# A change to a kernel

A Trainium2 kernel in raw Bass. Each change is traced through the code before it is run; then its result is given, and at the end why.

## The inputs

From the reference program:

~~~python
D_MODEL = 1024
BATCH = 1
SEQ = 512
DEPTH = 2
HEAD_DIM = 64
BLOCK = 128
DIFF_HEADS = 6
DIFF_QK_DIM = HEAD_DIM // 2
DIFF_V_DIM = HEAD_DIM
DIFF_WIDTH = DIFF_HEADS * DIFF_V_DIM
GMLP_GROUPS = 4
GMLP_GROUP_DIM = 64
GMLP_WIDTH = GMLP_GROUPS * GMLP_GROUP_DIM
CHUNK = 128
SWA_HEADS = 6
SWA_KV_HEADS = 2
SWA_GROUP = SWA_HEADS // SWA_KV_HEADS
SWA_WIDTH = SWA_HEADS * HEAD_DIM
WINDOW = 128
MIX_WIDTH = DIFF_WIDTH + GMLP_WIDTH + SWA_WIDTH
IN_SIZES = (DIFF_HEADS * 2 * DIFF_QK_DIM, DIFF_HEADS * 2 * DIFF_QK_DIM, DIFF_WIDTH,
            GMLP_WIDTH, GMLP_WIDTH,
            SWA_WIDTH, SWA_KV_HEADS * HEAD_DIM, SWA_KV_HEADS * HEAD_DIM)
IN_WIDTH = 384 + 384 + 384 + 256 + 256 + 384 + 128 + 128
D_FF = ((-(-8 * D_MODEL // 3) + 255) // 256) * 256
PLE_DIM = 256
N_ATTN_HEADS = DIFF_HEADS + SWA_HEADS
ALIBI_MAX_EXP = 8.0
EPS = 1e-6
NEG_INF = -1e30
RET_HEADS = 4
RET_DK = 128
RET_DV = 128
RET_CHUNK = 128
RET_THETA = 10000.0
DIL_HEADS = 8
DIL_DH = 64
def setup_inputs(seed=0):
    out = dict(first_inputs(seed))
    for name, value in second_inputs(seed + 1).items():
        if name != "x":
            out[name + "_2"] = value
    return out
def setup_inputs(seed=0):
    import zlib
    import numpy as np
    out = dict(_drawn_inputs(seed))
    spreads = {}
    factors = {'lam_q2': 6.723,
     'gmlp_ln_b': 4.587,
     'swa_sinks': 5.18,
     'g_ple_gate': 3.877,
     'ffn_pre_norm_2': 4.539,
     'gla_b_a_2': 5.654,
     'ffn_post_norm_2': 4.741}
    for name, (base, spread) in spreads.items():
        noise = np.random.default_rng([zlib.crc32(name.encode()), seed]).standard_normal(out[name].shape)
        drawn = base * np.exp(spread * noise) if base else spread * noise
        out[name] = __import__('jax').numpy.asarray(drawn.astype(out[name].dtype))
    for name, factor in factors.items():
        out[name] = (out[name] * factor).astype(out[name].dtype)
    return out
~~~

## The kernel

This version passes the check below. Parts that the changes do not touch are left out, as marked.

~~~python
import math
from contextlib import ExitStack
import numpy as np
import concourse.bass as bass
from concourse import mybir
F32 = mybir.dt.float32
F32R = mybir.dt.float32r
I32 = mybir.dt.int32
ACT = mybir.ActivationFunctionType
ALU = mybir.AluOpType
AX = mybir.AxisListType
P = 128
D = 1024
S = 512
KT = D // P
TB = S // P
EPS = 1e-6
NEG = -1e30
FT = 2816 // P
LAYERS = 2
RING = 4
# ... lines 22 to 28 left out
STAT, BCAST = 0, 1
LIN = (2, 3, 4, 5)
BACK = (2, 0, 3, 4, 5, 1, 6, 7)
# ... lines 32 to 39 stand in the diff
    s = np.exp2(-8.0 * k / 12)
    return s[6:], s[:6]
# ... lines 42 to 52 stand in the diff
class Linear:
    def __init__(self, n, u0, e0, m0, moving):
        self.n, self.u0, self.e0, self.m0, self.moving = n, u0, e0, m0, moving
def plan():
    u, e, m, out = 0, len(LIN), 0, {}
    for name, n, banks, moving in linears():
# ... lines 59 to 62 left out
    at, n = {}, 0
# ... lines 64 to 70 left out
        at[name] = n
# ... lines 72 to 77 left out
def program(nc, x_in, p_in, weights, cols_in, gmlp_in, dist_in, ident_in, rotary_in,
            ret_dil_in, gla_in, wa2_in, y_out):
    lin, UNITS = plan()
    col_at, NCOL = column_layout()
    with ExitStack() as ctx:
        def sb(name, shape, dt=F32):
            return ctx.enter_context(nc.sbuf_tensor(name, shape, dt))
        def sem(name):
            return ctx.enter_context(nc.semaphore(name))
        x = sb("x", [P, KT, S])
        mvh = sb("mvh", [P, KT, S], F32R)
        mvl = sb("mvl", [P, KT, S], F32R)
        big = sb("big", [P, 28, S])
# ... lines 91 to 98 left out
        ones = sb("ones", [P, P])
        rstd_b = sb("rstd_b", [P, S])
        diag = sb("diag", [P, TB, P])
        small = sb("small", [P, 320])
        g1, u1, s1 = scr[:, 0:2, :], scr[:, 2:4, :], scr[:, 4:6, :]
        sq = scr[:, 6:10, :]
# ... lines 105 to 124 left out
        var4, rstd4, neg_half = small[:, 128:132], small[:, 132:136], small[:, 136:137]
# ... lines 126 to 129 left out
        banks = [ctx.enter_context(nc.psum_tensor(f"bank{i}", [P, 512], F32)) for i in range(8)]
        x_loaded, p_loaded = [sem(f"x_loaded{i}") for i in range(4)], sem("p_loaded")
        cols_loaded = sem("cols_loaded")
        tables, consts = sem("tables"), sem("consts")
# ... lines 134 to 140 stand in the diff
        mv_hi, mv_lo = sem("mv_hi"), sem("mv_lo")
        x_ready = sem("x_ready")
        y_ready = sem("y_ready")
        ones_set = sem("ones_set")
        dve_chain, act_chain = sem("dve_chain"), sem("act_chain")
        sq_ready, sq_used, sums_done = sem("sq_ready"), sem("sq_used"), sem("sums_done")
        var_ready, rstd_done, bcast_done = sem("var_ready"), sem("rstd_done"), sem("bcast_done")
        y_scaled, y_taken = sem("y_scaled"), sem("y_taken")
# ... lines 149 to 151 left out
        gate_sig, z_ready = sem("gate_sig"), sem("z_ready")
# ... lines 153 to 180 left out
        def ge(eng, s, v):
            if not isinstance(v, int) or v > 0:
                eng.wait_ge(s, v)
# ... lines 184 to 214 left out
        def col(name, k=0, n=1):
            return cols[:, col_at[name] + k:col_at[name] + k + n]
# ... lines 217 to 291 left out
        B_DENSE = 13
# ... lines 293 to 320 left out
        NORM = {}
# ... lines 322 to 324 left out
        for l in range(LAYERS):
            for n in ("b_pre_in", "b_mix_in", "b_post_in"):
                NORM[f"{n}{l}"] = len(NORM)
        NORM["final"] = len(NORM)
# ... lines 329 to 343 stand in the diff
                        f"b_post_in{l}": f"b_mix{l}"})
        XIN = {k: XR[v] for k, v in XIN.items()}
# ... lines 346 to 379 left out
        def _(pool):
# ... lines 381 to 385 left out
            def splits(until):
                u0 = done[0]
                turns = (until - u0) // RING
                if turns:
                    with pool.Fori(0, turns) as t:
                        for j in range(RING):
                            split(t * RING + u0 + j, (u0 + j) % RING)
                for u in range(u0 + turns * RING, until):
                    split(u, u % RING)
                done[0] = until
# ... lines 396 to 448 left out
            def retention_units():
# ... lines 450 to 462 left out
                for h in range(RET_H):
                    at = slice(4 * h, 4 * h + 4)
                    pool.wait_ge(ret_var, h + 1)
# ... lines 466 to 494 stand in the diff
                    add_squares("a_in0", 2, 4)
                    splits(4)
                    add_squares("a_in0", 4, KT)
                    root("a_in0")
# ... lines 499 to 509 stand in the diff
                add_squares(f"a_ffn_out{l}", 0, KT - 1)
# ... lines 511 to 514 left out
                add_squares(gate, 2, 4)
# ... lines 516 to 526 stand in the diff
                up_to(name)
# ... lines 528 to 531 left out
        def _(act):
            chain = Chain(act, act_chain)
            def weight_hi(slot, loads):
                act.wait_ge(w_loaded[slot], loads)
                nc.scalar.activation(w_hi[:, slot, :], w_raw[:, slot, :], ACT.Copy).then_inc(w_hi_ready, 1)
            def after_unit(L, t, s):
                act.wait_ge(unit_done, t * RING + L.u0 + s + 1)
                loads = (L.u0 + s + RING) // RING + 1
                weight_hi((L.u0 + s) % RING, t * 16 + 16 * loads)
            def plain_units(L, beside=None):
# ... lines 542 to 544 left out
                unit_loop(act, 8, lambda t, s: after_unit(L, t, s))
# ... lines 546 to 554 stand in the diff
                    act.wait_ge(unit_done, up.u0 + n // 4 + 1)
                else:
                    act.wait_ge(ple_done, 6 * l + 3 * (n // 4) + n % 4 + 1)
                nc.scalar.activation(big[:, n, :], banks[LIN[n % 4]][:, :], ACT.Copy).then_inc(e_taken, 1)
            def moving_from_x(name, gain):
                L = lin[name]
                gate = name.startswith("a_gate")
                after_ffn = DOWN_BEFORE.get(name)
                if after_ffn is None:
                    ge(act, unit_done, L.u0 - 2 if gate else L.u0)
                for k in range(KT):
                    if gate and 1 <= k <= 4:
                        take_e(int(name[-1]), k + 3)
                    if gate and k in (1, 5):
                        after_unit(lin[f"a_ple_up{name[-1]}"], 0, k // 5)
                    if after_ffn and k == 3:
                        after_unit(lin[after_ffn], 0, FT - 1)
                    if name in XIN:
                        act.wait_ge(x_ready, XIN[name] + k + 1)
# ... lines 574 to 582 stand in the diff
                    after_unit(L, t, s)
                    if s % 2 == 0:
                        act.wait_ge(bank_free, t * RING + L.e0 + s + 1)
                        ring = (s // 2) % 2
                        nc.scalar.activation(s1[:, ring, :], g1[:, ring, :], ACT.Silu).then_inc(silu_done, 1)
# ... lines 588 to 788 left out
            def gla():
# ... lines 790 to 796 left out
                emit_gated(2 * LAYERS + TB + TB - 1, 0, 8, TB - 1)
# ... lines 798 to 804 stand in the diff
                for s in range(9):
# ... lines 806 to 811 left out
                for n in range(SLOTS):
# ... lines 813 to 828 stand in the diff
                act.wait_ge(p_lo, l + 1)
                for n in range(8):
                    if n < 7:
# ... lines 832 to 854 stand in the diff
                else:
# ... lines 856 to 873 left out
                ffn_in(f"b_post_in{l}")
# ... lines 875 to 895 stand in the diff
            def enter(name, gain, update=None):
                L = lin[name]
                for k in range(KT + 1):
                    if update is not None and k < KT:
                        update(k)
                    if k:
                        dve.wait_ge(mv_hi, L.m0 + k)
                        nc.vector.scalar_tensor_tensor(out=mvl[:, k - 1, :], in0=x[:, k - 1, :],
# ... lines 904 to 929 stand in the diff
                        dve.wait_ge(out_done, 7 * ffn_no(name) + k + 1)
                    else:
                        dve.wait_ge(unit_done, lin[name].u0 + FT)
                    nc.vector.scalar_tensor_tensor(out=x[:, k, :], in0=banks[BACK[k]][:, :], scalar=0.5,
                                                   in1=x[:, k, :], op0=ALU.mult, op1=ALU.add).then_inc(x_ready, 1)
                return update
            def add_mix(L):
                def update(k):
                    dve.wait_ge(unit_done, L.u0 + k + 1)
                    nc.vector.tensor_tensor(x[:, k, :], banks[BACK[k]][:, :], x[:, k, :],
                                            ALU.add).then_inc(x_ready, 1)
# ... lines 941 to 1318 left out
            def gla(m0):
# ... lines 1320 to 1345 left out
                gated_low(TB - 1, m0, scr[:, 8:10, :])
# ... lines 1347 to 1355 stand in the diff
                        lam(l)
                    evacuate(l, s)
                for n in range(SLOTS):
# ... lines 1359 to 1371 stand in the diff
                dve.wait_ge(y_taken, 8 * (l + 1))
# ... lines 1373 to 1391 stand in the diff
                if l == 0:
                    rstd_ready("b_mix_in0")
                    nc.vector.tensor_copy(rstd_b[:, :], banks[BCAST][:, :]).then_inc(rstd_spread, 1)
# ... lines 1395 to 1408 left out
                update = add_down(f"b_post_out{l}")
# ... lines 1410 to 1412 left out
            for k in range(KT):
                nc.vector.scalar_tensor_tensor(out=y[:, k, :], in0=x[:, k, :], scalar=col("final", k),
                                               in1=banks[BCAST][:, :], op0=ALU.mult,
# ... lines 1416 to 1426 stand in the diff
                def body(t, s):
                    slot = (L.u0 + s) % RING
                    pe.wait_ge(w_lo_ready, t * RING + L.u0 + s + 1)
                    bank = banks[BACK[s] if name in back else LIN[s % 4]]
                    if name not in back:
                        pe.wait_ge(bank_free, t * RING + L.e0 + s - 3)
                    for k in range(8):
# ... lines 1434 to 1471 stand in the diff
                        pe.wait_ge(w_lo_ready, L.u0 + k + 1)
                        pe.wait_ge(bank_free, L.e0 + k - 3)
                        if name.startswith("a_gate"):
                            pe.wait_ge(e_taken, 8 * int(name[-1]) + 5 + k)
                        for i in range(k + 1):
                            of_x(k, i)
# ... lines 1478 to 1484 stand in the diff
                    if j == 2:
                        spread(name)
                if L.n == 2 * FT:
                    rest(L, body, RING, 1)
                    s = L.n - 1
                    pe.wait_ge(w_lo_ready, L.u0 + s + 1)
                    pe.wait_ge(bank_free, L.e0 + s - 3)
                    for i in range(KT):
                        k = (hidden_slot(name) + i) % KT
                        last = three(banks[LIN[s % 4]], (L.u0 + s) % RING, k, k, i == 0, i == KT - 1)
                        if i == 3:
# ... lines 1496 to 1507 stand in the diff
                    body(0, i)
                turns = (L.n - tail - done - head) // RING
# ... lines 1510 to 1513 left out
            def from_cat(name):
                L, body = wide(name)
                pe.wait_ge(mv_lo, L.m0 + L.moving)
# ... lines 1517 to 1816 left out
            def partial(l, i, k0, k1):
                out = lin[f"a_out{l}"]
                if k0 == 0:
                    pe.wait_ge(w_lo_ready, out.u0 + i + 1)
                    if i < 2:
                        pe.wait_ge(bank_free, lin[f"a_in{l}"].e0 + 17 + i)
                for k in range(k0, k1):
                    if i == 0 and k < 5:
                        pe.wait_ge(mv_lo, moved(l, ("d0", "d1", "d2", "g0", "g1")[k]) + 1)
                    last = three(banks[BACK_A[i]], (out.u0 + i) % RING, k, k, k == 0, k == KT - 1)
                if k1 == KT:
                    last.then_inc(unit_done, 1)
            def attention_tail(l):
# ... lines 1830 to 1840 left out
                pe.wait_ge(mv_lo, moved(l, "w2") + 1)
                transpose_out(w_block(l, TB - 1), [banks[MISC]], 3, onorm[:, 1:2, :])
                partial(l, 3, 0, 5)
# ... lines 1844 to 1851 stand in the diff
                    last = nc.tensor.transpose(dst[m // 4][:, (m % 4) * P:(m % 4 + 1) * P],
# ... lines 1853 to 1865 left out
            def values_beside(l, s):
                if s in (7, 8):
                    pe.wait_ge(bank_free, lin[f"a_in{l}"].e0 + s)
                    transpose_value(f"a{l}", s - 7, banks[4 + s - 7])
# ... lines 1870 to 1907 left out
            def gla():
                pe.wait_ge(kt_copied, GLA_H)
                pe.wait_ge(gsc_masked, GLA_H)
                for b in range(TB + 1):
# ... lines 1912 to 1939 left out
                    if b:
                        r = b - 1
                        transpose_out(GLA_BLOCK0 + r, [banks[4 + 2 * (r % 2)], banks[5 + 2 * (r % 2)]], 8,
# ... lines 1943 to 1957 stand in the diff
                sum_squares(f"a_ffn_out{l}")
                ple_tile(l, 3)
                pe.wait_ge(y_taken, 8 * l + BACK.index(BCAST) + 1)
# ... lines 1961 to 1971 stand in the diff
                    for n in range(DIL_GROUPS + RET_SLOTS):
# ... lines 1973 to 1977 left out
                else:
                    from_x("b_mix_in1", beside_gla)
                    pe.wait_ge(bank_free, lin["b_mix_in1"].e0 + lin["b_mix_in1"].n)
# ... lines 1981 to 2027 left out
    at, n = column_layout()
# ... lines 2029 to 2107 left out
~~~

## The check

Each version is built for the chip and then run in the instruction-level simulator with its race detector on. The run must end, and the outputs must be finite and agree with the reference within bounds. A version can fail by a data race, a semaphore race, a deadlock, NaN or inf, wrong values, a read of memory that it has not written, or a refusal by the build. The simulator fills memory that was never written with NaN and refuses most reads of bytes that still belong to an earlier tile.

## Change 1, to the kernel above

~~~diff
--- before.py
+++ after.py
@@ -32,8 +32,10 @@
 SCORE = (0, 1, 6, 7)
 OUT, MISC = 5, 7
 OUT_B, MISC_B = 7, 1
-BACK_A = (2, 3, 0, 1, 4, 5, 6, 7)
+BACK_A = (2, 3, 0, 1, 4, 5, 6, 7, 2, 3, 4)
 A_TILES = tuple(range(9)) + (11, 12, 13, 14, 15, 16, 17, 9, 10)
+HALF = (slice(0, S // 2), slice(S // 2, S))
+SPLIT_FROM = 5
 B_TILES = tuple(range(24, 28)) + tuple(range(16, 24)) + tuple(range(16))
 def slopes():
     k = np.arange(1, 13, dtype=np.float32)
@@ -42,11 +44,11 @@
 def linears():
     out = []
     for l in range(LAYERS):
-        out += [(f"a_in{l}", 18, 18, 8), (f"a_out{l}", 8, 0, 9), (f"a_ffn_in{l}", 2 * FT, 2 * FT, 8),
-                (f"a_ffn_out{l}", FT, 0, FT), (f"a_ple_up{l}", 2, 0, 0), (f"a_gate{l}", 8, 8, 8)]
+        out += [(f"a_in{l}", 18, 18, 16 if l else 8), (f"a_out{l}", 8, 0, 9), (f"a_ffn_in{l}", 2 * FT, 2 * FT, 16),
+                (f"a_ffn_out{l}", FT, 0, FT), (f"a_ple_up{l}", 2, 0, 0), (f"a_gate{l}", 8, 11, 8)]
     for l in range(LAYERS):
         n, cat = ((28, 8), (25, 4))[l]
-        out += [(f"b_pre_in{l}", 2 * FT, 2 * FT, 8), (f"b_pre_out{l}", FT, 0, FT),
+        out += [(f"b_pre_in{l}", 2 * FT, 2 * FT, 8 if l else 16), (f"b_pre_out{l}", FT, 0, FT),
                 (f"b_mix_in{l}", n, n, 8), (f"b_mix_out{l}", 8, 0, cat),
                 (f"b_post_in{l}", 2 * FT, 2 * FT, 8), (f"b_post_out{l}", FT, 0, FT)]
     return out
@@ -134,7 +136,7 @@
         out_stored = sem("out_stored")
         w_loaded = [sem(f"w_loaded{i}") for i in range(RING)]
         w_hi_ready, w_lo_ready = sem("w_hi_ready"), sem("w_lo_ready")
-        unit_done = sem("unit_done")
+        unit_done, half_done = sem("unit_done"), sem("half_done")
         mv_free = sem("mv_free")
         out_done = sem("out_done")
         bank_free = sem("bank_free")
@@ -329,15 +331,39 @@
         DIRECT = {"final": 5}
         for l in range(LAYERS):
             DIRECT.update({f"a_out{l}": KT - 1, f"a_ffn_out{l}": KT - 1, f"a_ple{l}": KT - 1})
-        SUMS, n_sums = {}, 0
+        SPLIT_POST = [f"{n}{l}" for l in range(LAYERS) for n in ("a_out", "a_ple")]
+        SPLIT_PRE = ["a_ffn_in0", "a_in1", "a_ffn_in1", "b_pre_in0"]
+        SQUARES, SQ, STEP, SUMS, n_sq, n_step, n_sums = {}, {}, {}, {}, 0, 0, 0
         for n in NORM:
+            if n in SPLIT_POST:
+                parts = [(k, None) for k in range(SPLIT_FROM)] + [(k, h) for h in (0, 1) for k in range(SPLIT_FROM, KT)]
+            elif n in SPLIT_PRE:
+                parts = [(k, h) for h in (0, 1) for k in range(KT)]
+            else:
+                parts = [(k, None) for k in range(KT)]
+            SQUARES[n], SQ[n], STEP[n] = parts, n_sq, n_step
+            n_sq += len(parts)
+            n_step += 2 if n in SPLIT_POST else 1
             if n not in DIRECT:
                 n_sums += 1
             SUMS[n] = n_sums
-        XR = {}
+        def part(half):
+            return slice(0, S) if half is None else HALF[half]
+        def blocks(half):
+            return range(TB) if half is None else range(2 * half, 2 * half + 2)
+        def sq_at(name, i):
+            k, half = SQUARES[name][i]
+            return sq[:, k % 4, part(half)]
+        def last_square(name, half):
+            return SQUARES[name].index((KT - 1, half))
+        GATE_ITEMS = SQUARES["a_ple0"]
+        def half_before(l, name):
+            return 6 * l + (3 if name == "a_gate" else 0)
+        XR, n_xr = {}, 0
         for n in [f"a_{k}{l}" for l in range(LAYERS) for k in ("mix", "ffn", "ple")] + [
                 f"b_{k}{l}" for l in range(LAYERS) for k in ("pre", "mix", "post")]:
-            XR[n] = 8 * len(XR)
+            XR[n] = n_xr
+            n_xr += 16 if n[0] == "a" and n[2] in "mp" else 8
         XIN = {"a_in1": "a_ple0", "b_pre_in0": "a_ple1", "b_pre_in1": "b_post0"}
         for l in range(LAYERS):
             XIN.update({f"a_ffn_in{l}": f"a_mix{l}", f"a_gate{l}": f"a_ffn{l}", f"b_mix_in{l}": f"b_pre{l}",
@@ -466,29 +492,46 @@
                     nc.gpsimd.tensor_tensor(sm_y[:, at], ret_vars[:, at], neg_half.broadcast_to([P, TB]),
                                             ALU.pow).then_inc(ret_rstd, 1)
             acc = diag[:, :, :].rearrange("p a b -> p (a b)")
-            def add_squares(name, k0, k1):
-                n = NORM[name]
-                for k in range(max(k0, 1), k1):
-                    pool.wait_ge(sq_ready, 8 * n + k + 1)
+            def add_squares(name, i0, i1):
+                base = SQ[name]
+                for i in range(i0, i1):
+                    k, half = SQUARES[name][i]
+                    at = acc[:, part(half)]
+                    if k == 0:
+                        continue
+                    pool.wait_ge(sq_ready, base + i + 1)
                     if k == 1:
-                        nc.gpsimd.tensor_tensor(acc, sq[:, 0, :], sq[:, 1, :], ALU.add).then_inc(sq_used, 2)
+                        nc.gpsimd.tensor_tensor(at, sq_at(name, i - 1), sq_at(name, i), ALU.add).then_inc(sq_used, 2)
                     else:
-                        pool.wait_ge(sq_used, 8 * n + k)
-                        nc.gpsimd.tensor_tensor(acc, acc, sq[:, k % 4, :], ALU.add).then_inc(sq_used, 1)
-            def root(name):
-                n = NORM[name]
-                pool.wait_ge(var_ready, n + 1)
+                        pool.wait_ge(sq_used, base + i)
+                        nc.gpsimd.tensor_tensor(at, at, sq_at(name, i), ALU.add).then_inc(sq_used, 1)
+            def root(name, half=None):
+                n = STEP[name]
+                at = slice(0, TB) if half is None else slice(2 * half, 2 * half + 2)
+                pool.wait_ge(var_ready, n + 1 + (half or 0))
                 ge(pool, bcast_done, n)
-                nc.gpsimd.tensor_tensor(rstd4, var4, neg_half.broadcast_to([P, TB]), ALU.pow).then_inc(rstd_done, 1)
+                nc.gpsimd.tensor_tensor(rstd4[:, at], var4[:, at], neg_half.broadcast_to([P, at.stop - at.start]),
+                                        ALU.pow).then_inc(rstd_done, 1)
+            def second_half(name, following):
+                u0, post = lin[following].u0, SPLIT_FROM
+                add_squares(name, post - 1, post + 2)
+                root(name, 0)
+                splits(u0 + 2)
+                add_squares(name, post + 3, post + 4)
+                splits(u0 + 3)
+                add_squares(name, post + 4, post + 5)
+                splits(u0 + 4)
+                add_squares(following, 0, 4)
+                root(name, 1)
+                add_squares(following, 4, 16)
+                root(following)
             def up_to(name):
                 splits(lin[name].u0 + RING)
                 add_squares(name, 0, KT)
                 root(name)
             for l in range(LAYERS):
                 a, out = lin[f"a_in{l}"], lin[f"a_out{l}"]
-                if l:
-                    up_to("a_in1")
-                else:
+                if l == 0:
                     splits(2)
                     add_squares("a_in0", 0, 2)
                     splits(3)
@@ -499,11 +542,10 @@
                 splits(a.u0 + 9 + RING)
                 for n in range(max(UNIT_SLOT.values()) + 1):
                     attention_slot(l, n)
-                for k in range(KT - 1):
+                for k in range(SPLIT_FROM):
                     splits(out.u0 + RING + k + 1)
-                    add_squares(f"a_out{l}", k, k + 1)
-                root(f"a_out{l}")
-                up_to(f"a_ffn_in{l}")
+                    add_squares(f"a_out{l}", k, min(k + 1, SPLIT_FROM - 1))
+                second_half(f"a_out{l}", f"a_ffn_in{l}")
                 gate = f"a_gate{l}"
                 u0 = lin[gate].u0
                 splits(u0 + 1)
@@ -516,11 +558,11 @@
                 splits(u0 + 4)
                 add_squares(gate, 4, KT)
                 root(gate)
-                for k in range(KT):
+                for k in range(SPLIT_FROM):
                     splits(u0 + RING + k)
-                    add_squares(f"a_ple{l}", k - 1, k)
-                root(f"a_ple{l}")
-            up_to("b_pre_in0")
+                    add_squares(f"a_ple{l}", max(k - 1, 0), k)
+                splits(u0 + RING + SPLIT_FROM)
+                second_half(f"a_ple{l}", "b_pre_in0" if l else "a_in1")
             up_to("b_mix_in0")
             retention_units()
             for name in ("b_post_in0", "b_pre_in1", "b_mix_in1", "b_post_in1"):
@@ -546,9 +588,9 @@
                 for s in range(8, L.n):
                     after_unit(L, 0, s)
                     beside(s)
-            def square(norm, k, src):
-                ge(act, sq_used, 8 * norm + k - 3)
-                nc.scalar.activation(sq[:, k % 4, :], src, ACT.Square).then_inc(sq_ready, 1)
+            def square(name, i, src):
+                ge(act, sq_used, SQ[name] + i - 3)
+                nc.scalar.activation(sq_at(name, i), src, ACT.Square).then_inc(sq_ready, 1)
             def take_e(l, n):
                 up = lin[f"a_ple_up{l}"]
                 if n % 4 == 3:
@@ -574,9 +616,32 @@
                     else:
                         act.wait_ge(x_loaded[k // 2], 16)
                     nc.scalar.activation(mvh[:, k, :], x[:, k, :], ACT.Copy, scale=col(gain, k)).then_inc(mv_hi, 1)
-                    square(NORM[name], k, x[:, k, :])
+                    square(name, k, x[:, k, :])
                     if name == "a_in0" and k in (0, 2, 4):
                         weight_hi(k // 2 + 1, 16)
+            def move(name, gain, i):
+                k, half = SQUARES[name][i]
+                act.wait_ge(x_ready, XIN[name] + i + 1)
+                nc.scalar.activation(mvh[:, k, part(half)], x[:, k, part(half)], ACT.Copy,
+                                     scale=col(gain, k)).then_inc(mv_hi, 1)
+            def square_x(name, i):
+                k, half = SQUARES[name][i]
+                square(name, i, x[:, k, part(half)])
+            def second_half(L, taken, following, gain):
+                i = SPLIT_FROM
+                taken(i + 3)
+                after_unit(L, 0, i)
+                taken(i + 4)
+                move(following, gain, 0)
+                after_unit(L, 0, i + 1)
+                square_x(following, 0)
+                move(following, gain, 1)
+                square_x(following, 1)
+                taken(i + 5)
+                after_unit(L, 0, i + 2)
+                for i in range(2, 16):
+                    move(following, gain, i)
+                    square_x(following, i)
             def ffn_in(name):
                 L, f0 = lin[name], FFN[name]
                 def body(t, s):
@@ -798,7 +863,8 @@
             weight_hi(0, 16)
             act.wait_ge(cols_loaded, 16)
             for l in range(LAYERS):
-                moving_from_x(f"a_in{l}", f"a_pre{l}")
+                if l == 0:
+                    moving_from_x("a_in0", "a_pre0")
                 act.dma_start(tab[:, 1280:2560], dist_in).then_inc(tables, 16)
                 act.dma_start(tab[:, 0:1280], gmlp_in[l]).then_inc(tables, 16)
                 L = lin[f"a_in{l}"]
@@ -813,16 +879,22 @@
                     attention_slot(l, n)
                 window_high(l, TB - 1)
                 L = lin[f"a_out{l}"]
-                for i in range(8):
-                    if i < 7:
-                        after_unit(L, 0, i)
+                def out_taken(i):
+                    k, half = SQUARES[f"a_out{l}"][i]
+                    if half == 0:
+                        act.wait_ge(half_done, half_before(l, "a_out") + k - SPLIT_FROM + 1)
                     else:
-                        act.wait_ge(unit_done, L.u0 + 8)
-                    square(NORM[f"a_out{l}"], i, banks[BACK_A[i]][:, :])
-                    nc.scalar.activation(y[:, i, :], banks[BACK_A[i]][:, :], ACT.Copy,
-                                         scale=col(f"a_post{l}", i)).then_inc(y_scaled, 1)
-                after_unit(L, 0, 7)
-                moving_from_x(f"a_ffn_in{l}", f"a_pre_ffn{l}")
+                        act.wait_ge(unit_done, L.u0 + k + 1)
+                    src = banks[BACK_A[i]][:, part(half)]
+                    square(f"a_out{l}", i, src)
+                    nc.scalar.activation(y[:, k, part(half)], src, ACT.Copy,
+                                         scale=col(f"a_post{l}", k)).then_inc(y_scaled, 1)
+                for i in range(SPLIT_FROM):
+                    after_unit(L, 0, i)
+                    out_taken(i)
+                for i in range(SPLIT_FROM, KT):
+                    out_taken(i)
+                second_half(L, out_taken, f"a_ffn_in{l}", f"a_pre_ffn{l}")
                 act.dma_start(y[:, 0:2, :], p_in[l]).then_inc(p_loaded, 16)
                 ffn_in(f"a_ffn_in{l}")
                 ffn_out(f"a_ffn_out{l}", f"a_ffn_in{l}")
@@ -832,23 +904,37 @@
                         act.wait_ge(out_done, 7 * ffn_no(f"a_ffn_out{l}") + n + 1)
                     else:
                         act.wait_ge(unit_done, lin[f"a_ffn_out{l}"].u0 + FT)
-                    square(NORM[f"a_ffn_out{l}"], n, banks[BACK[n]][:, :])
+                    square(f"a_ffn_out{l}", n, banks[BACK[n]][:, :])
                 after_unit(lin[f"a_ffn_out{l}"], 0, FT - 1)
                 for n in range(4):
                     take_e(l, n)
                 moving_from_x(f"a_gate{l}", f"a_gate{l}")
                 L = lin[f"a_gate{l}"]
-                for i in range(8):
-                    after_unit(L, 0, i)
+                def sigmoid(i):
+                    at = part(GATE_ITEMS[i][1])
                     act.wait_ge(bank_free, L.e0 + i + 1)
-                    nc.scalar.activation(s1[:, i % 2, :], g1[:, i % 2, :], ACT.Sigmoid).then_inc(gate_sig, 1)
+                    nc.scalar.activation(s1[:, i % 2, at], g1[:, i % 2, at], ACT.Sigmoid).then_inc(gate_sig, 1)
+                def z_taken(i):
+                    k, half = GATE_ITEMS[i]
+                    act.wait_ge(z_ready, 11 * l + i + 1)
+                    square(f"a_ple{l}", i, y[:, k, part(half)])
+                def gate_taken(i):
+                    sigmoid(i)
+                    z_taken(i)
+                for i in range(KT):
+                    if i < SPLIT_FROM:
+                        after_unit(L, 0, i)
+                    sigmoid(i)
                     if i:
-                        act.wait_ge(z_ready, 8 * l + i)
-                        square(NORM[f"a_ple{l}"], i - 1, y[:, i - 1, :])
-                act.wait_ge(z_ready, 8 * l + 8)
-                square(NORM[f"a_ple{l}"], 7, y[:, 7, :])
+                        z_taken(i - 1)
+                z_taken(KT - 1)
+                if l:
+                    second_half(L, gate_taken, "b_pre_in0", "b_pre0")
+                else:
+                    second_half(L, gate_taken, "a_in1", "a_pre1")
             for l in range(LAYERS):
-                moving_from_x(f"b_pre_in{l}", f"b_pre{l}")
+                if l:
+                    moving_from_x("b_pre_in1", "b_pre1")
                 if l == 0:
                     act.dma_start(tab[:, :], ret_dil_in).then_inc(tables, 16)
                     act.dma_start(y[:, 0:4, :], rotary_in).then_inc(tables, 16)
@@ -875,21 +961,27 @@
                 ffn_out(f"b_post_out{l}", f"b_post_in{l}", tail=4 if l else 0)
             for k in range(KT):
                 act.wait_ge(x_ready, XR["b_post1"] + k + 1)
-                square(NORM["final"], k, x[:, k, :])
+                square("final", k, x[:, k, :])
         @block.vector
         def _(dve):
             chain = Chain(dve, dve_chain)
             def rsqrt(out, src, scale, n):
                 inverse_root(nc.vector, chain, out, src, scale, sm_x[:, 0:n], sm_t[:, 0:n])
-            def variance(name):
-                if name in DIRECT:
-                    dve.wait_ge(sq_used, 8 * (NORM[name] + 1))
+            def variance(name, half=None):
+                if half is not None:
+                    dve.wait_ge(sq_used, SQ[name] + last_square(name, half) + 1)
+                elif name in DIRECT:
+                    dve.wait_ge(sq_used, SQ[name] + KT)
                 else:
                     dve.wait_ge(sums_done, SUMS[name])
-                nc.vector.tensor_scalar(var4, banks[STAT][:, 0:TB], 1.0 / D, EPS, ALU.mult, ALU.add).then_inc(var_ready, 1)
+                at = slice(0, TB) if half is None else slice(2 * half, 2 * half + 2)
+                nc.vector.tensor_scalar(var4[:, at], banks[STAT][:, at], 1.0 / D, EPS, ALU.mult,
+                                        ALU.add).then_inc(var_ready, 1)
+            def spread_ready(name, half=None):
+                dve.wait_ge(bcast_done, STEP[name] + 1 + (half or 0))
             def rstd_ready(name):
                 variance(name)
-                dve.wait_ge(bcast_done, NORM[name] + 1)
+                spread_ready(name)
             def rstd(name):
                 rstd_ready(name)
                 chain(nc.vector.tensor_copy(rstd_b[:, :], banks[BCAST][:, :]))
@@ -904,26 +996,47 @@
                                                        scalar=col(gain, k - 1), in1=mvh[:, k - 1, :].bitcast(F32),
                                                        op0=ALU.mult, op1=ALU.subtract).then_inc(mv_lo, 1)
             def post(name, gain=None):
-                def scaled_to_bank(k):
-                    out = banks[6 + k % 2][:, :]
-                    if gain is None:
-                        last = nc.vector.tensor_tensor(out, y[:, k, :], banks[BCAST][:, :], ALU.mult)
-                    else:
-                        last = nc.vector.scalar_tensor_tensor(out=out, in0=y[:, k, :], scalar=col(gain, k),
-                                                              in1=banks[BCAST][:, :], op0=ALU.mult, op1=ALU.mult)
-                    last.then_inc(dve_chain, 1)
-                    chain.n += 1
-                def update(k):
+                def update(k, half=None):
+                    at, h0 = part(half), KT * (half or 0)
+                    def scaled_to_bank(k):
+                        out, rstd = banks[6 + k % 2][:, at], banks[STAT if half else BCAST][:, at]
+                        if gain is None:
+                            last = nc.vector.tensor_tensor(out, y[:, k, at], rstd, ALU.mult)
+                        else:
+                            last = nc.vector.scalar_tensor_tensor(out=out, in0=y[:, k, at], scalar=col(gain, k),
+                                                                  in1=rstd, op0=ALU.mult, op1=ALU.mult)
+                        last.then_inc(dve_chain, 1)
+                        chain.n += 1
                     if k == 0:
                         scaled_to_bank(0)
                     own = chain.n
                     if k + 1 < KT:
                         if k:
-                            dve.wait_ge(x_ready, XR[name] + k)
+                            dve.wait_ge(x_ready, XR[name] + h0 + k)
                         scaled_to_bank(k + 1)
                     dve.wait_ge(dve_chain, own)
-                    nc.vector.tensor_tensor(x[:, k, :], banks[6 + k % 2][:, :], x[:, k, :], ALU.add).then_inc(x_ready, 1)
+                    nc.vector.tensor_tensor(x[:, k, at], banks[6 + k % 2][:, at], x[:, k, at],
+                                            ALU.add).then_inc(x_ready, 1)
                 return update
+            def enter_halves(name, gain, norm, update, beside):
+                L = lin[name]
+                def low(k, half):
+                    at = part(half)
+                    dve.wait_ge(mv_hi, L.m0 + KT * half + k + 1)
+                    nc.vector.scalar_tensor_tensor(out=mvl[:, k, at], in0=x[:, k, at], scalar=col(gain, k),
+                                                   in1=mvh[:, k, at].bitcast(F32), op0=ALU.mult,
+                                                   op1=ALU.subtract).then_inc(mv_lo, 1)
+                for half in range(2):
+                    spread_ready(norm, half)
+                    for k in range(KT + 1):
+                        if k < KT:
+                            update(k, half)
+                            if half == 0:
+                                beside(k)
+                        if k:
+                            low(k - 1, half)
+                        if half == 0 and k == 5:
+                            variance(norm, 1)
             def add_down(name):
                 def update(k):
                     if k < 7:
@@ -1347,9 +1460,9 @@
             nc.vector.memset(ones[:, :], 1.0).then_inc(ones_set, 1)
             chain(nc.vector.memset(small[:, :], 0.0))
             nc.vector.memset(neg_half, -0.5).then_inc(bank_free, len(LIN))
-            update = None
             for l in range(LAYERS):
-                enter(f"a_in{l}", f"a_pre{l}", update)
+                if l == 0:
+                    enter("a_in0", "a_pre0")
                 rstd(f"a_in{l}")
                 for s in range(9):
                     if s == 5:
@@ -1359,13 +1472,17 @@
                     attention_slot(l, n)
                 window_normalised(l, TB - 1)
                 window_low(l, TB - 1)
-                rstd_ready(f"a_out{l}")
-                dve.wait_ge(y_scaled, 8 * (l + 1))
-                enter(f"a_ffn_in{l}", f"a_pre_ffn{l}", post(f"a_mix{l}"))
+                variance(f"a_out{l}", 0)
+                dve.wait_ge(y_scaled, 11 * l + 8)
+                mixed = post(f"a_mix{l}")
+                def second_taken(k):
+                    if k == 5:
+                        dve.wait_ge(y_scaled, 11 * (l + 1))
+                enter_halves(f"a_ffn_in{l}", f"a_pre_ffn{l}", f"a_out{l}", mixed, second_taken)
                 rstd(f"a_ffn_in{l}")
                 ffn_out(f"a_ffn_out{l}", ffn_in(f"a_ffn_in{l}"))
                 for n in range(KT):
-                    dve.wait_ge(sq_ready, 8 * NORM[f"a_ffn_out{l}"] + n + 1)
+                    dve.wait_ge(sq_ready, SQ[f"a_ffn_out{l}"] + n + 1)
                     nc.vector.tensor_scalar(y[:, n, :], banks[BACK[n]][:, :], col(f"a_post_ffn{l}", n), None,
                                             ALU.mult).then_inc(y_taken, 1)
                 rstd_ready(f"a_ffn_out{l}")
@@ -1373,19 +1490,45 @@
                 enter(f"a_gate{l}", f"a_gate{l}", post(f"a_ffn{l}"))
                 rstd(f"a_gate{l}")
                 L = lin[f"a_gate{l}"]
-                for i in range(9):
-                    if i < 8:
-                        dve.wait_ge(unit_done, L.u0 + i + 1)
-                        nc.vector.tensor_tensor(g1[:, i % 2, :], banks[LIN[i % 4]][:, :], rstd_b[:, :],
-                                                ALU.mult).then_inc(bank_free, 1)
+                def gate_taken(i):
+                    k, half = GATE_ITEMS[i]
+                    if half == 0:
+                        dve.wait_ge(half_done, half_before(l, "a_gate") + k - SPLIT_FROM + 1)
+                    else:
+                        dve.wait_ge(unit_done, L.u0 + k + 1)
+                    at = part(half)
+                    nc.vector.tensor_tensor(g1[:, i % 2, at], banks[LIN[i % 4]][:, at], rstd_b[:, at],
+                                            ALU.mult).then_inc(bank_free, 1)
+                def gated(i):
+                    k, half = GATE_ITEMS[i]
+                    at = part(half)
+                    dve.wait_ge(gate_sig, 11 * l + i + 1)
+                    nc.vector.tensor_tensor(y[:, k, at], s1[:, i % 2, at], big[:, k, at],
+                                            ALU.mult).then_inc(z_ready, 1)
+                for i in range(KT):
+                    gate_taken(i)
                     if i:
-                        dve.wait_ge(gate_sig, 8 * l + i)
-                        nc.vector.tensor_tensor(y[:, i - 1, :], s1[:, (i - 1) % 2, :], big[:, i - 1, :],
-                                                ALU.mult).then_inc(z_ready, 1)
-                rstd_ready(f"a_ple{l}")
-                update = post(f"a_ple{l}", f"a_ple{l}")
+                        gated(i - 1)
+                gated(KT - 1)
+                gate_taken(8)
+                variance(f"a_ple{l}", 0)
+                gated(8)
+                gate_taken(9)
+                def second_taken(k):
+                    if k == 0:
+                        gated(9)
+                    if k == 1:
+                        gate_taken(10)
+                    if k == 2:
+                        gated(10)
+                if l:
+                    enter_halves("b_pre_in0", "b_pre0", "a_ple1", post("a_ple1", "a_ple1"), second_taken)
+                else:
+                    enter_halves("a_in1", "a_pre1", "a_ple0", post("a_ple0", "a_ple0"), second_taken)
+            update = None
             for l in range(LAYERS):
-                enter(f"b_pre_in{l}", f"b_pre{l}", update)
+                if l:
+                    enter("b_pre_in1", "b_pre1", update)
                 rstd(f"b_pre_in{l}")
                 ffn_out(f"b_pre_out{l}", ffn_in(f"b_pre_in{l}"))
                 enter(f"b_mix_in{l}", f"b_mix{l}", add_down(f"b_pre_out{l}"))
@@ -1416,11 +1559,12 @@
                                                op1=ALU.mult).then_inc(y_ready, 1)
         @block.tensor
         def _(pe):
-            def three(bank, slot, tile, k, first, last):
+            def three(bank, slot, tile, k, first, last, half=None):
                 hi, lo = w_hi[:, slot, tile * P:(tile + 1) * P], w_lo[:, slot, tile * P:(tile + 1) * P]
-                nc.tensor.matmul(bank[:, :], hi, mvh[:, k, :], start=first, stop=False)
-                nc.tensor.matmul(bank[:, :], hi, mvl[:, k, :], start=False, stop=False)
-                return nc.tensor.matmul(bank[:, :], lo, mvh[:, k, :], start=False, stop=last)
+                at = part(half)
+                nc.tensor.matmul(bank[:, at], hi, mvh[:, k, at], start=first, stop=False)
+                nc.tensor.matmul(bank[:, at], hi, mvl[:, k, at], start=False, stop=False)
+                return nc.tensor.matmul(bank[:, at], lo, mvh[:, k, at], start=False, stop=last)
             def wide(name):
                 L = lin[name]
                 back = [f"b_mix_out{l}" for l in range(LAYERS)]
@@ -1434,38 +1578,71 @@
                         last = three(bank, slot, k, k, k == 0, k == 7)
                     last.then_inc(unit_done, 1)
                 return L, body
-            def sum_squares(name):
-                n = NORM[name]
+            def sum_squares(name, half=None):
+                base, bs = SQ[name], blocks(half)
                 first = DIRECT.get(name, KT)
-                pe.wait_ge(sq_used, 8 * n + first)
-                for b in range(TB):
-                    last = nc.tensor.matmul(banks[STAT][:, b:b + 1], diag[:, b, :], ones[:, 0:1], start=(b == 0),
+                end = last_square(name, half) + 1 if half is not None else len(SQUARES[name])
+                pe.wait_ge(sq_used, base + end - (KT - first))
+                for b in bs:
+                    last = nc.tensor.matmul(banks[STAT][:, b:b + 1], diag[:, b, :], ones[:, 0:1], start=(b == bs[0]),
                                             stop=(first == KT), skip_group_check=True)
-                for k in range(first, KT):
-                    pe.wait_ge(sq_ready, 8 * n + k + 1)
-                    for b in range(TB):
-                        last = nc.tensor.matmul(banks[STAT][:, b:b + 1], sq[:, k % 4, b * P:(b + 1) * P], ones[:, 0:1],
-                                                start=False, stop=(k == KT - 1), skip_group_check=True)
+                for i in range(end - (KT - first), end):
+                    pe.wait_ge(sq_ready, base + i + 1)
+                    for j, b in enumerate(bs):
+                        last = nc.tensor.matmul(banks[STAT][:, b:b + 1], sq_at(name, i)[:, j * P:(j + 1) * P],
+                                                ones[:, 0:1], start=False, stop=(i == end - 1), skip_group_check=True)
                 if first == KT:
                     last.then_inc(sums_done, 1)
                 else:
                     last.then_inc(sq_used, KT - first)
-            def spread(name):
+            def spread(name, half=None):
                 if NORM[name] == 0:
                     pe.wait_ge(consts, 16)
-                pe.wait_ge(rstd_done, NORM[name] + 1)
-                for b in range(TB):
-                    last = nc.tensor.matmul(banks[BCAST][:, b * P:(b + 1) * P], rstd4[:, b:b + 1].broadcast_to([P, P]),
+                pe.wait_ge(rstd_done, STEP[name] + 1 + (half or 0))
+                for b in blocks(half):
+                    last = nc.tensor.matmul(banks[STAT if half else BCAST][:, b * P:(b + 1) * P], rstd4[:, b:b + 1].broadcast_to([P, P]),
                                             ident[:, :], start=True, stop=True)
                 last.then_inc(bcast_done, 1)
-            def from_x(name, beside=None, units=None):
+            def halves(norm, product):
+                for half in range(2):
+                    for i in range(SPLIT_FROM, KT):
+                        for k in range(KT):
+                            last = product(i, k, half)
+                            if half and i == SPLIT_FROM + 1 and k == 4:
+                                spread(norm, 0)
+                        last.then_inc(unit_done if half else half_done, 1)
+                        if half and i == SPLIT_FROM:
+                            if norm.startswith("a_out"):
+                                pe.wait_ge(y_scaled, 11 * int(norm[-1]) + BACK_A.index(BCAST) + 1)
+                            sum_squares(norm, 0)
+            def from_x(name, beside=None, units=None, after=None):
                 L, body = wide(name)
+                half, m0 = None, L.m0
                 def of_x(j, k):
-                    last = three(banks[LIN[j]], (L.u0 + j) % RING, k, k, k == 0, k == KT - 1)
-                    if k == KT - 1:
+                    last = three(banks[LIN[j]], (L.u0 + j) % RING, k, k, k == 0, k == KT - 1, half)
+                    if k == KT - 1 and half != 0:
                         last.then_inc(unit_done, 1)
+                if name in SPLIT_PRE:
+                    half = 0
+                    for k in range(KT):
+                        pe.wait_ge(mv_lo, m0 + k + 1)
+                        for j in range(min(k, RING)):
+                            of_x(j, k)
+                        if k < RING:
+                            pe.wait_ge(w_lo_ready, L.u0 + k + 1)
+                            if after.startswith("a_ple"):
+                                pe.wait_ge(bank_free, L.e0 - 2 + min(k, 2))
+                            else:
+                                pe.wait_ge(y_scaled, 11 * int(after[-1]) + 9 + min(k, 2))
+                            for i in range(k + 1):
+                                of_x(k, i)
+                        if k == 3:
+                            sum_squares(after, 1)
+                        if k == 5:
+                            spread(after, 1)
+                    half, m0 = 1, m0 + KT
                 for k in range(KT - 3):
-                    pe.wait_ge(mv_lo, L.m0 + k + 1)
+                    pe.wait_ge(mv_lo, m0 + k + 1)
                     for j in range(min(k, RING)):
                         of_x(j, k)
                     if k < RING:
@@ -1478,7 +1655,7 @@
                 for j in range(RING):
                     for k in range(KT - 3, KT):
                         if j == 0:
-                            pe.wait_ge(mv_lo, L.m0 + k + 1)
+                            pe.wait_ge(mv_lo, m0 + k + 1)
                         of_x(j, k)
                     if j == 0:
                         sum_squares(name)
@@ -1496,12 +1673,13 @@
                             last.then_inc(mv_free, 1)
                     last.then_inc(unit_done, 1)
                     return
-                if beside is None:
+                if beside is None and units is None:
                     rest(L, body, RING)
                     return
                 for s in range(RING, units or L.n):
                     body(0, s)
-                    beside(s)
+                    if beside is not None:
+                        beside(s)
             def rest(L, body, done, tail=0):
                 head = (L.n - tail - done) % RING
                 for i in range(done, done + head):
@@ -1844,8 +2022,26 @@
                 pe.wait_ge(mv_lo, moved(l, "w3") + 1)
                 for i in range(RING):
                     partial(l, i, 5, KT)
-                for i in range(RING, KT):
-                    partial(l, i, 0, KT)
+                partial(l, RING, 0, KT)
+                out = lin[f"a_out{l}"]
+                def product(i, k, half):
+                    if k == 0 and half == 0:
+                        pe.wait_ge(w_lo_ready, out.u0 + i + 1)
+                    n = i + 3 * half
+                    if k == 0 and half:
+                        pe.wait_ge(y_scaled, 11 * l + BACK_A.index(BACK_A[n]) + 1)
+                    return three(banks[BACK_A[n]], (out.u0 + i) % RING, k, k, k == 0, k == KT - 1, half)
+                halves(f"a_out{l}", product)
+            def gate_units(l):
+                L = lin[f"a_gate{l}"]
+                def product(i, k, half):
+                    if k == 0 and half == 0:
+                        pe.wait_ge(w_lo_ready, L.u0 + i + 1)
+                    n = i + 3 * half
+                    if k == 0:
+                        pe.wait_ge(bank_free, L.e0 + n - 3)
+                    return three(banks[LIN[n % 4]], (L.u0 + i) % RING, k, k, k == 0, k == KT - 1, half)
+                halves(f"a_ple{l}", product)
             def transpose_out(block_n, dst, tiles, src):
                 pe.wait_ge(onorm_ready, block_n + 1)
                 for m in range(tiles):
@@ -1943,15 +2139,11 @@
                                       scr[:, 4 + 2 * (r % 2):6 + 2 * (r % 2), :])
             pe.wait_ge(ones_set, 1)
             for l in range(LAYERS):
-                from_x(f"a_in{l}", lambda s: values_beside(l, s), 9)
+                from_x(f"a_in{l}", lambda s: values_beside(l, s), 9, "a_ple0" if l else None)
                 for n in range(SLOTS):
                     attention_slot(l, n)
                 attention_tail(l)
-                pe.wait_ge(y_scaled, 8 * l + BACK_A.index(STAT) + 1)
-                sum_squares(f"a_out{l}")
-                pe.wait_ge(y_scaled, 8 * l + BACK_A.index(BCAST) + 1)
-                spread(f"a_out{l}")
-                from_x(f"a_ffn_in{l}")
+                from_x(f"a_ffn_in{l}", after=f"a_out{l}")
                 down(f"a_ffn_out{l}")
                 for n in range(3):
                     ple_tile(l, n)
@@ -1961,11 +2153,10 @@
                 spread(f"a_ffn_out{l}")
                 for n in range(4, 8):
                     ple_tile(l, n)
-                from_x(f"a_gate{l}")
-                sum_squares(f"a_ple{l}")
-                spread(f"a_ple{l}")
+                from_x(f"a_gate{l}", units=SPLIT_FROM)
+                gate_units(l)
             for l in range(LAYERS):
-                from_x(f"b_pre_in{l}")
+                from_x(f"b_pre_in{l}", after=None if l else "a_ple1")
                 down(f"b_pre_out{l}")
                 if l == 0:
                     from_x("b_mix_in0", beside_mixer, B_DENSE)
~~~

### Trace

1. Hunks in order.
- BACK_A grows to 11 entries (items 8, 9, 10 on banks 2, 3, 4); HALF and SPLIT_FROM are new.
- `linears()`: 11 bank_free counts per gate; 16 moving counts for a_in1, a_ffn_in and b_pre_in0.
- New semaphore half_done. New tables SQUARES, SQ and STEP; XR now has 16 steps for the mix and ple updates.
- Pool: add_squares, root, second_half, order of splits. It touches diag, sq, sq_used, var4 and rstd4.
- ACT: square, move, second_half, out_taken, gate items. It touches sq, mvh, y, s1, sq_ready, y_scaled, gate_sig.
- DVE: variance by half, post by half, enter_halves, gate items. It touches STAT, BCAST, banks 6 and 7, x, mvl, g1, y.
- PE: three, sum_squares, spread (second half into STAT), halves, from_x by half, gate_units.

2. Item numbers. a_out has (0..4, full) as items 0..4, (5,0),(6,0),(7,0) as 5..7, and (5,1),(6,1),(7,1) as 8..10. Its step is 11. a_ffn_in0 has 16 items, (k,0) then (k,1). With B = SQ["a_out0"], SQ["a_ffn_in0"] = B+11. DIRECT stays 7, so PE sums items 7 and 10 and Pool sums the others.

3. PSUM for the halves of a_out. Does a product meet undrained data? Item 8 goes to bank 2 after y_scaled 11l+1, item 9 to bank 3 after +2, item 10 to bank 4 after +5. Items 0, 1 and 4 held those banks. `sum_squares(norm, 0)` waits y_scaled 11l+4, which covers banks 0 and 1. from_x starts banks 2, 3, 4 at y_scaled 11l+9, +10, +11, and bank 5 (item 5) is covered by those. DVE writes banks 6 and 7 after 11l+8. These close.

4. start=True clears bits over the whole bank. Does a second half destroy an open group? In from_x the half-0 loop runs k=0..7 for every j before half 1 begins, and halves() finishes each product before the next. No group is open when the other half starts.

5. half_done: three from a_out, three from the gate, so bases 6l and 6l+3 match half_before. unit_done still rises once per unit, at half 1. bank_free for the gate: items 8, 9, 10 wait e0+5, e0+6, e0+7, namely the drain of items 4, 5, 6 on banks 2, 3, 4. The following from_x waits e0_next-2, -1, 0, which are items 8, 9, 10. Right.

6. mvh overwrite. move(f,0) writes half 0 while PE may still run half-1 products. Its x_ready comes after `spread(norm, 0)`, issued when half 1 of unit 6 is at k == 4, and PE matmuls complete in order, so all half-0 reads are finished. Disjoint columns remain.

7. Is there a cycle at the gate? ACT takes item 9 before move 0; it needs gated(9), which DVE issues in beside(0) after update(0). Item 10 is taken after move 1 and square f1; DVE issues gate_taken(10) after update(1), and gated(10) follows update(2), which needs no new ACT result. The chain progresses.

8. sq_ready order. ACT issues squares 8, 9, f0, f1, 10, f2, so the counts are B+9, B+10, B+11, B+12, B+13, B+14. PE's wait for item 10 is B+11, met already by f0. Does PE read sq slot 3, half 1, too early? `sum_squares(after, 1)` stands after `mv_lo` m0+4, which needs mv_hi of move 3. ACT issues move 3 after taken(10) and its queue is strict FIFO. That orders the read. Pool's f1 wait is B+13, which means square 10 and everything before it. Closed for sq_ready.

9. sq_used order. Pool uses items 0..6, PE item 7 (B+8), Pool item 8 after `sq_used >= B+8` (B+9), and item 9 after B+9 (B+10). The next increments:
- PE, item 10: `last.then_inc(sq_used, KT - first)`, +1, in from_x after k == 3.
- Pool, f1: `add_squares(following, 0, 4)` stands before `root(name, 1)`. At k == 1 it waits only sq_ready B+13, then `.then_inc(sq_used, 2)`.
Is f1 ordered after PE's item 10? The branch has no sq_used wait; only f2 waits sq_used B+13. Before f1 stands splits(u0+4), needing unit 7 done; that is before from_x, not after its sum_squares. PE too waits w_lo_ready for unit u0+3 at k == 3, then issues its products (7 at that k, 21 matmuls) before the sum. So f1 and PE's sum are unordered, and f1 can well be first: B+10 goes to B+12.

10. Who waits in that range? `variance(norm, 1)` waits `SQ[name] + last_square(name, half) + 1` = B+11 and then reads STAT[:, 2:4]. Pool's f1 alone meets that. Does something else hold DVE? It stands after low(4,0), which needs mv_hi m0+5, move 4. ACT's move 4 follows square f3, whose wait is SQ_f+3-3 = B+11, again met by f1. Square f5 waits B+13, which truly includes PE's +1, but it comes after move 5, and variance stands before low(5). x_ready is DVE's own. Nothing requires PE's sum.

11. Consequence: the wait at B+11 can be met by either Pool's +2 or PE's +1. If Pool's comes first, DVE reads STAT columns 2:4 while PE still writes bank 0, or before. This occurs for a_out0, a_ple0, a_out1 and a_ple1. In the earlier code the next norm's squares depended on x updated with the whole rstd, hence on the completed sum; the half split removed that order.

12. Remaining places. Diag half 0 is rewritten by f1 after Pool waited B+8, so PE's read of it is done; half 1 is rewritten at f9 after root(name,1). The STAT second-half broadcast is read by DVE until update(7,1), and `sum_squares(name)` of the following norm stands after the last mv_lo. var4 and rstd4 halves are disjoint. The sq slots written by f2 and f3 held items 6 and 7, used by B+8.

13. Weighing: banks, weight slots, counts and progress close. One fault stands: two unordered producers on sq_used around the threshold B+11, first met in layer 0's a_out/a_ffn_in0. The detector should report it as a semaphore race, with the data race on STAT as its other face. If timing puts PE first and the detector judges only that schedule, the version could pass.

Verdict before the run: it fails with a semaphore race (chance of passing: 21 in 100).

### Result

The version failed with a semaphore race.

~~~text
SemaphoreRace: PE (I-9839) increments semaphore 128:sq_used from 20 to 21 and is not ordered after Activation (I-2082)'s wait for it >= 19, which can be met by Pool (I-412) (incremented it to 20) and also by this update: on hardware the wait may pass after either.
~~~

## Trying a fix

Step 9 found this fault. With B = 8, Pool's f1 takes `sq_used` from 18 to 20 and PE's item 10 from 20 to 21; Activation's wait for 19 is square f3's from step 10. The `k == 1` branch must wait for the count before its pair.

~~~diff
--- before.py
+++ after.py
@@ -502,4 +502,5 @@
                     pool.wait_ge(sq_ready, base + i + 1)
                     if k == 1:
+                        ge(pool, sq_used, base + i - 1)
                         nc.gpsimd.tensor_tensor(at, sq_at(name, i - 1), sq_at(name, i), ALU.add).then_inc(sq_used, 2)
                     else:
~~~

Pool's f1 now waits for 19, so PE's increment to 19 precedes the step to 21, and the waits of square f3 and `variance(norm, 1)` truly cover PE's sum. PE's sum needs moves 0 to 3 and splits up to `u0 + 4`, none of which needs f1, so no cycle arises. For f9 the count is Pool's own. The remaining risk is a fault in later layers that this one hid. Chance of passing: 77 in 100.

The patched version passed the check.

The run confirms that ordering Pool's f1 behind PE's item 10 clears the race; no chip run was made. The patch cures the fault, giving up f1's add ahead of PE's sum. "must wait" is too strong: the `half` sums could signal `sums_done` instead, with thresholds recounted. "With B = 8" rests on the left-out start of `NORM`, though the counts in the message fit it, and the progress claim for `splits` rests on the left-out `split`.

## Why change 1 failed

For a wait for at least a count, an increment that it did not count, but that could meet it in place of one that it counted, is safe only when ordered after the wait or after the increments that it counted. Here it was ordered after neither. Before the change every following square needed x updated with the whole rstd, hence PE's finished sum.

A chip would be exposed. The reported ACT wait alone protects nothing still being read, since item 7 was consumed earlier. But DVE's `variance(norm, 1)` could read STAT early or beside PE's writes; the Trainium skill's page "PSUM — Partial Sum Buffer" makes the latter a collision.

The trace in hindsight. The forecast of the trace was right. Step 9 decided it, and step 10 finds two exposed waits, DVE's variance and ACT's square f3; step 11 then builds the consequence on DVE's, while the message names the ACT wait. Step 10 leaves out square f4, whose wait for B+12 is also met by Pool's f1 without PE's increment. Step 9's remark that splits need "unit 7 done" rests on the left-out `split`. Step 9 also puts all 7 products at k == 3 after the `w_lo_ready` wait, but three of them come before it and four (12 matmuls) after; the race does not depend on this. On the doubt in step 13, the message shows that the detector judges more than the simulated order; that run had Pool first, so the case with PE first was not tried. The second face it named, the early STAT read, is gone in the patched version, where f1's increment comes after PE's, so DVE's wait covers the sum.

To carry over. When a norm is split so that the next norm's squares may start before its last sum, list every engine that increments the shared counter and check each threshold against every order of those increments that the waits and the data dependences allow.
